# Output projection rewritten as a seven-product Strassen–Winograd block multiply, with merge, weight preparation and residual add reorganised around it

A Trainium2 kernel in Tile, reviewed for correctness before it was run.

## The reference

~~~python
import jax, jax.numpy as jnp
from jax import lax
import numpy as np
D_MODEL = 1024
BATCH = 1
SEQ = 512
DEPTH = 1
HEAD_DIM = 64
FOX_HEADS = 8
MOBA_HEADS = 8
FOX_WIDTH = FOX_HEADS * HEAD_DIM
MOBA_WIDTH = MOBA_HEADS * HEAD_DIM
ROPE_DIM = HEAD_DIM // 4
ROPE_THETA = 500000.0
FOX_Q_BLOCK = 128
FOX_FORGET_BIAS = 2.0
MOBA_BLOCK = 256
MOBA_TOPK = 3
MOBA_Q_CHUNK = 32
RMS_EPS = 1e-6
IN_SPLITS = (FOX_WIDTH, FOX_WIDTH, FOX_WIDTH, FOX_WIDTH,
             MOBA_WIDTH, MOBA_WIDTH, MOBA_WIDTH, MOBA_WIDTH,
             D_MODEL, D_MODEL, FOX_HEADS)
IN_WIDTH = 4 * FOX_WIDTH + 4 * MOBA_WIDTH + 2 * D_MODEL + FOX_HEADS
kernel_name = "fox_moba_gated_hybrid"
def rms_norm(x, g):
    xf = x.astype(jnp.float32)
    y = xf * lax.rsqrt(jnp.mean(xf * xf, axis=-1, keepdims=True) + RMS_EPS)
    return (y * g.astype(jnp.float32)).astype(x.dtype)
def split_cols(t, sizes):
    outs, off = [], 0
    for size in sizes:
        outs.append(t[..., off:off + size])
        off += size
    return outs
def to_heads(t, n_heads):
    b, s, _ = t.shape
    return t.reshape(b, s, n_heads, HEAD_DIM).transpose(0, 2, 1, 3)
def from_heads(t):
    b, h, s, d = t.shape
    return t.transpose(0, 2, 1, 3).reshape(b, s, h * d)
def partial_rope(t, positions):
    half = ROPE_DIM // 2
    inv_freq = ROPE_THETA ** (-jnp.arange(0, half, dtype=jnp.float32) * 2.0 / ROPE_DIM)
    ang = positions.astype(jnp.float32)[:, None] * inv_freq[None, :]
    cos, sin = jnp.cos(ang), jnp.sin(ang)
    tf = t.astype(jnp.float32)
    x1, x2, rest = tf[..., :half], tf[..., half:ROPE_DIM], tf[..., ROPE_DIM:]
    rot = jnp.concatenate([x1 * cos - x2 * sin, x2 * cos + x1 * sin, rest], axis=-1)
    return rot.astype(t.dtype)
def fox_attention(q, k, v, log_f):
    b, h, s, d = q.shape
    scale = d ** -0.5
    c = jnp.cumsum(log_f, axis=-1)
    kpos = jnp.arange(s)
    n_blocks = s // FOX_Q_BLOCK
    def one_block(i):
        start = i * FOX_Q_BLOCK
        qb = lax.dynamic_slice_in_dim(q, start, FOX_Q_BLOCK, axis=2)
        cb = lax.dynamic_slice_in_dim(c, start, FOX_Q_BLOCK, axis=2)
        logits = jnp.einsum("bhqd,bhkd->bhqk", qb, k).astype(jnp.float32) * scale
        logits = logits + cb[..., :, None] - c[..., None, :]
        qpos = start + jnp.arange(FOX_Q_BLOCK)
        logits = jnp.where(kpos[None, :] <= qpos[:, None], logits, -jnp.inf)
        p = jax.nn.softmax(logits, axis=-1)
        return jnp.einsum("bhqk,bhkd->bhqd", p.astype(v.dtype), v)
    out = lax.map(one_block, jnp.arange(n_blocks))
    return out.transpose(1, 2, 0, 3, 4).reshape(b, h, s, d)
def moba_attention(q, k, v):
    b, h, s, d = q.shape
    scale = d ** -0.5
    n_kb = -(-s // MOBA_BLOCK)
    s_pad = n_kb * MOBA_BLOCK
    pad = ((0, 0), (0, 0), (0, s_pad - s), (0, 0))
    q, k, v = jnp.pad(q, pad), jnp.pad(k, pad), jnp.pad(v, pad)
    kb = k.reshape(b, h, n_kb, MOBA_BLOCK, d)
    vb = v.reshape(b, h, n_kb, MOBA_BLOCK, d)
    k_mean = jnp.mean(kb.astype(jnp.float32), axis=3)
    n_sel = min(MOBA_TOPK, n_kb)
    blk_ids = jnp.arange(n_kb)
    b_ix = jnp.arange(b)[:, None, None, None]
    h_ix = jnp.arange(h)[None, :, None, None]
    n_chunks = s_pad // MOBA_Q_CHUNK
    def one_chunk(ci):
        start = ci * MOBA_Q_CHUNK
        own = start // MOBA_BLOCK
        qc = lax.dynamic_slice_in_dim(q, start, MOBA_Q_CHUNK, axis=2)
        gate = jnp.einsum("bhtd,bhnd->bhtn", qc.astype(jnp.float32), k_mean)
        gate = jnp.where(blk_ids < own, gate, -jnp.inf)
        _, sel = lax.top_k(gate, n_sel)
        valid = sel < own
        k_sel = kb[b_ix, h_ix, sel]
        v_sel = vb[b_ix, h_ix, sel]
        s_sel = jnp.einsum("bhtd,bhtnld->bhtnl", qc, k_sel).astype(jnp.float32) * scale
        s_sel = jnp.where(valid[..., None], s_sel, -jnp.inf)
        s_sel = s_sel.reshape(b, h, MOBA_Q_CHUNK, n_sel * MOBA_BLOCK)
        k_own = lax.dynamic_index_in_dim(kb, own, axis=2, keepdims=False)
        v_own = lax.dynamic_index_in_dim(vb, own, axis=2, keepdims=False)
        s_own = jnp.einsum("bhtd,bhld->bhtl", qc, k_own).astype(jnp.float32) * scale
        qpos = start + jnp.arange(MOBA_Q_CHUNK)
        kpos = own * MOBA_BLOCK + jnp.arange(MOBA_BLOCK)
        s_own = jnp.where(kpos[None, :] <= qpos[:, None], s_own, -jnp.inf)
        p = jax.nn.softmax(jnp.concatenate([s_sel, s_own], axis=-1), axis=-1).astype(v.dtype)
        p_sel = p[..., :n_sel * MOBA_BLOCK].reshape(b, h, MOBA_Q_CHUNK, n_sel, MOBA_BLOCK)
        p_own = p[..., n_sel * MOBA_BLOCK:]
        return (jnp.einsum("bhtnl,bhtnld->bhtd", p_sel, v_sel)
                + jnp.einsum("bhtl,bhld->bhtd", p_own, v_own))
    out = lax.map(one_chunk, jnp.arange(n_chunks))
    out = out.transpose(1, 2, 0, 3, 4).reshape(b, h, s_pad, d)
    return out[:, :, :s]
def setup_inputs(seed: int = 0) -> dict:
    key = jax.random.key(seed)
    ks = jax.random.split(key, 12)
    f32 = jnp.float32
    x = jax.random.normal(ks[0], (BATCH, SEQ, D_MODEL), f32)
    norm_g = 1.0 + 0.02 * jax.random.normal(ks[1], (DEPTH, D_MODEL), f32)
    w_in = jax.random.normal(ks[2], (DEPTH, D_MODEL, IN_WIDTH), f32) * D_MODEL ** -0.5
    b_f = FOX_FORGET_BIAS + 0.1 * jax.random.normal(ks[3], (DEPTH, FOX_HEADS), f32)
    b_gate = 0.02 * jax.random.normal(ks[4], (DEPTH, 2, D_MODEL), f32)
    fox_q_g = 1.0 + 0.02 * jax.random.normal(ks[5], (DEPTH, HEAD_DIM), f32)
    fox_k_g = 1.0 + 0.02 * jax.random.normal(ks[6], (DEPTH, HEAD_DIM), f32)
    moba_q_g = 1.0 + 0.02 * jax.random.normal(ks[7], (DEPTH, HEAD_DIM), f32)
    moba_k_g = 1.0 + 0.02 * jax.random.normal(ks[8], (DEPTH, HEAD_DIM), f32)
    w_fox = jax.random.normal(ks[9], (DEPTH, FOX_WIDTH, D_MODEL), f32) * FOX_WIDTH ** -0.5
    w_moba = jax.random.normal(ks[10], (DEPTH, MOBA_WIDTH, D_MODEL), f32) * MOBA_WIDTH ** -0.5
    w_out = jax.random.normal(ks[11], (DEPTH, D_MODEL, D_MODEL), f32) * D_MODEL ** -0.5
    return {"x": x, "norm_g": norm_g, "w_in": w_in, "b_f": b_f, "b_gate": b_gate,
            "fox_q_g": fox_q_g, "fox_k_g": fox_k_g, "moba_q_g": moba_q_g,
            "moba_k_g": moba_k_g, "w_fox": w_fox, "w_moba": w_moba, "w_out": w_out}
def reference(x, norm_g, w_in, b_f, b_gate, fox_q_g, fox_k_g, moba_q_g, moba_k_g,
              w_fox, w_moba, w_out):
    seq = x.shape[1]
    positions = jnp.arange(seq, dtype=jnp.int32)
    for layer in range(DEPTH):
        h = rms_norm(x, norm_g[layer])
        proj = h @ w_in[layer]
        fq, fk, fv, fz, mq, mk, mv, mz, ga, gb, fl = split_cols(proj, IN_SPLITS)
        q = rms_norm(to_heads(fq, FOX_HEADS), fox_q_g[layer])
        k = rms_norm(to_heads(fk, FOX_HEADS), fox_k_g[layer])
        v = to_heads(fv, FOX_HEADS)
        log_f = jax.nn.log_sigmoid((fl + b_f[layer]).astype(jnp.float32)).transpose(0, 2, 1)
        y_fox = from_heads(fox_attention(q, k, v, log_f)) * jax.nn.silu(fz)
        q = partial_rope(rms_norm(to_heads(mq, MOBA_HEADS), moba_q_g[layer]), positions)
        k = partial_rope(rms_norm(to_heads(mk, MOBA_HEADS), moba_k_g[layer]), positions)
        v = to_heads(mv, MOBA_HEADS)
        y_moba = from_heads(moba_attention(q, k, v)) * jax.nn.silu(mz)
        merged = (jax.nn.sigmoid(ga + b_gate[layer, 0]) * (y_fox @ w_fox[layer])
                  + jax.nn.sigmoid(gb + b_gate[layer, 1]) * (y_moba @ w_moba[layer]))
        x = x + merged @ w_out[layer]
    return x
_drawn_inputs = setup_inputs
def setup_inputs(seed=0):
    import zlib
    import numpy as np
    out = dict(_drawn_inputs(seed))
    spreads = {}
    factors = {'norm_g': 8.0,
     'b_f': 6.431,
     'b_gate': 8.0,
     'fox_q_g': 8.0,
     'fox_k_g': 8.0,
     'moba_q_g': 8.0,
     'moba_k_g': 8.0}
    for name, (base, spread) in spreads.items():
        noise = np.random.default_rng([zlib.crc32(name.encode()), seed]).standard_normal(out[name].shape)
        drawn = base * np.exp(spread * noise) if base else spread * noise
        out[name] = __import__('jax').numpy.asarray(drawn.astype(out[name].dtype))
    for name, factor in factors.items():
        out[name] = (out[name] * factor).astype(out[name].dtype)
    return out
~~~

## The kernel before

This version passed the check below.

Parts that the change does not touch are left out, as marked.

~~~python
from contextlib import ExitStack
import concourse.bass as bass
import concourse.tile as tile
from concourse import mybir
from concourse._compat import with_exitstack
F32 = mybir.dt.float32
F32R = mybir.dt.float32r
AF = mybir.ActivationFunctionType
OP = mybir.AluOpType
AX = mybir.AxisListType
P = 128
S = 512
D = 1024
NT = S // P
KT = D // P
HD = 64
CW = 256
EPS = 1e-6
NEG = -3.0e38
WARM = 8
WR = 4
C_NG, C_BG, C_FQ, C_FK, C_MQ, C_MK, C_BF, C_GQ, C_GK, C_END = 0, 8, 24, 25, 26, 27, 28, 36, 52, 68
@with_exitstack
def fox_moba_kernel(ctx: ExitStack, tc, xT, x, w_in, w_fl, w_fox, w_moba, w_out, cst, rope, out):
    nc = tc.nc
    V, A, G, T = nc.vector, nc.scalar, nc.gpsimd, nc.tensor
    con = ctx.enter_context(tc.tile_pool(name="con", bufs=1))
    sb = ctx.enter_context(tc.tile_pool(name="sb", bufs=1))
    dr = ctx.enter_context(tc.tile_pool(name="dr", bufs=1, space=bass.MemoryType.DRAM))
    ps = ctx.enter_context(tc.tile_pool(name="ps", bufs=1, space=bass.MemoryType.PSUM))
    stage = {}
    def enter(name):
        if stage:
            stage.pop("guard").__exit__(None, None, None)
        stage["guard"] = tc.tile_pool(name=name, bufs=1, reuse_waits="tile")
        stage["pool"] = stage["guard"].__enter__()
    def t2(tag, bufs, name, shape=(P, 512), dt=F32):
        pool = stage["pool"] if tag in ("qs", "pt", "pc", "ys") else sb
        return pool.tile(list(shape), dt, name=name, tag=tag, bufs=bufs)
    def pst(tag, bufs, name):
        return ps.tile([P, 512], F32, name=name, tag=tag, bufs=bufs)
    def pj(name):
        return pst("pj", 2, name)
    def tp(name):
        return pst("tp", 3, name)
    XT, RAW = {}, {}
    def first_loads():
        def xt(eng, k):
            XT[k] = t2("y", 15, f"xt{k}")
            eng.dma_start(out=XT[k], in_=xT[:, k, :])
        def w(k0, k1):
            hf = k0 // 4
            if hf not in RAW:
                RAW[hf] = sb.tile([P, 4, CW], F32, name=f"wr_fqa{hf}", tag="wr", bufs=WR)
            nc.sync.dma_start(out=RAW[hf][:, k0 - 4 * hf:k1 - 4 * hf], in_=w_in[0, :, k0:k1, :])
        nc.scalar.dma_start(out=cs, in_=cst)
        w(0, 1)
        xt(nc.sync, 0)
        w(1, 2)
        xt(nc.sync, 1)
        w(2, 4)
        xt(nc.sync, 2)
        xt(nc.sync, 3)
        w(4, 8)
        for k in range(4, KT):
            xt(nc.sync, k)
    cs = con.tile([P, C_END], F32, name="cs")
    rp = con.tile([P, NT, 32], F32, name="rp")
    wfl = con.tile([P, KT, 8], F32, name="wfl")
    def col(c, n=1):
        return cs[:, c:c + n]
    ident = con.tile([P, P], F32, name="ident")
    triU = con.tile([P, P], F32, name="triU")
    ones = con.tile([P, P], F32, name="ones")
    mask = con.tile([P, 512], F32, name="mask")
    enter("start")
    first_loads()
    wsc = t2("u", 4, "wsc", (P, 2))
    V.memset(wsc, 0.0)
    A.activation(wsc, wsc, AF.Square)
    warm = t2("u", 4, "warm", dt=F32R)
    V.memset(warm.bitcast(F32), 0.0)
    wps = pst("tp", 3, "warm_ps")
    for i in range(WARM):
        T.matmul(wps, warm[:, :P], warm, start=True, stop=True)
    G.memset(ones, 1.0)
    G.affine_select(ident, ones, pattern=[[1, P]], compare_op=OP.is_equal, fill=0.0,
                    base=0, channel_multiplier=-1)
    G.affine_select(triU, ones, pattern=[[1, P]], compare_op=OP.is_ge, fill=0.0,
                    base=0, channel_multiplier=-1)
    G.memset(mask, 0.0)
    G.affine_select(mask[:, 384:512], mask[:, 384:512], pattern=[[-1, P]], compare_op=OP.is_ge,
                    fill=NEG, base=0, channel_multiplier=1)
    Gh = con.tile([P, KT, S], F32R, name="Gh")
    Gl = con.tile([P, KT, S], F32R, name="Gl")
    Z = {}
    def split_x(*ks):
        for k in ks:
            xt = XT[k]
            zh, zl = Z[k] = [stage["pool"].tile([P, S], F32R, name=f"Z{hl}{k}") for hl in "hl"]
            A.activation(zh, xt, AF.Copy, scale=col(C_NG + k))
            V.scalar_tensor_tensor(zl, xt, col(C_NG + k), zh.bitcast(F32), op0=OP.mult, op1=OP.subtract)
    chunks = {}
    def split(src, n, name, half=False):
        hi = sb.tile([P, 4, 264], F32R, name=f"wh_{name}", tag="wh", bufs=4)
        lo = sb.tile([P, 4, 264], F32R, name=f"wl_{name}", tag="wl", bufs=4)
        A.activation(hi[:, :, 0:n], src, AF.Copy)
        for eng, q in ((V, slice(0, 2)), (G, slice(2, 4))) if half else ((V, slice(0, 4)),):
            eng.tensor_tensor(out=lo[:, q, 0:n], in0=src[:, q], in1=hi[:, q, 0:n].bitcast(F32), op=OP.subtract)
        return hi, lo
    def load_fl(name, c0, hf):
        raw = sb.tile([P, 4, CW], F32, name=f"wr_{name}{hf}", tag="qk", bufs=4)
        nc.sync.dma_start(out=raw, in_=w_in[c0 // CW, :, 4 * hf:4 * hf + 4, :])
        hi, lo = split(raw, CW, f"{name}{hf}")
        f = wfl[:, 4 * hf:4 * hf + 4, :]
        A.activation(hi[:, :, CW:264], f, AF.Copy)
        V.tensor_tensor(out=lo[:, :, CW:264], in0=f, in1=hi[:, :, CW:264].bitcast(F32), op=OP.subtract)
        chunks.setdefault(name, []).append((hi, lo))
    def first_split(hf, between):
        raw = RAW[hf]
        hi = sb.tile([P, 4, 264], F32R, name=f"wh_fqa{hf}", tag="wh", bufs=4)
        lo = sb.tile([P, 4, 264], F32R, name=f"wl_fqa{hf}", tag="wl", bufs=4)
        for q, xs in enumerate(between):
            k = slice(2 * q, 2 * q + 2) if hf else slice(max(q, 2 * q - 2), max(q + 1, 2 * q))
            if hf == 0 and q < 2:
                V.tensor_copy(hi[:, k, :CW], raw[:, k])
            else:
                A.activation(hi[:, k, :CW], raw[:, k], AF.Copy)
            V.tensor_tensor(out=lo[:, k, :CW], in0=raw[:, k], in1=hi[:, k, :CW].bitcast(F32), op=OP.subtract)
            split_x(*xs)
        chunks.setdefault("fqa", []).append((hi, lo))
    COLS = {}
    off = 0
    for nm in ("fq", "fk", "fv", "fz", "mq", "mk", "mv", "mz"):
        for hfn in ("a", "b"):
            COLS[nm + hfn] = off
            off += CW
    for nm in ("ga", "gb"):
        for i in range(4):
            COLS[f"{nm}{i}"] = off
            off += CW
    HALF = [False]
    loads, preps, first_prep = [], [], {}
    done = {"loads": 0, "preps": 0}
    def pump(i):
        while True:
            j = done["loads"]
            if j < len(loads) and (j < WR or loads[j - WR][1] < done["preps"]):
                loads[j][0]()
                done["loads"] += 1
            elif done["preps"] < len(preps) and done["preps"] <= i + 3:
                preps[done["preps"]]()
                done["preps"] += 1
            else:
                return
    def stream(name):
        first_prep[name] = len(preps)
        if name[0] == "G":
            group(name)
            return
        w, n, cnt = ((w_fox, int(name[2]), 1) if name[:2] == "wf" else (w_moba, int(name[2]), 1) if name[:2] == "wm"
                     else (w_out, int(name[2]), 2) if name[:2] == "wo" else (w_in, COLS[name] // CW, 2))
        for hf in range(cnt):
            raw = {}
            def load(hf=hf, raw=raw):
                raw[0] = sb.tile([P, 4, CW], F32, name=f"wr_{name}{hf}", tag="wr", bufs=WR)
                nc.sync.dma_start(out=raw[0], in_=w[n, :, 4 * hf:4 * hf + 4, :])
            def prep(hf=hf, raw=raw):
                chunks.setdefault(name, []).append(split(raw[0], CW, f"{name}{hf}", HALF[0] and name[1] in "qkvz"))
            loads.append((load, len(preps)))
            preps.append(prep)
    ms2 = con.tile([P, NT, 2], F32, name="ms2")
    mm = con.tile([P, NT], F32, name="mm")
    r = con.tile([P, NT], F32, name="r")
    e2 = con.tile([P, NT], F32, name="e2")
    mh = con.tile([P, 8], F32, name="mh")
    def x_stats():
        G.memset(mh, -0.5)
        for t in range(NT):
            for hf in range(2):
                xt = t2("y", 15, f"x{t}{hf}")
                nc.sync.dma_start(out=xt, in_=x[t * P:(t + 1) * P, hf * 512:(hf + 1) * 512])
                j = t2("u", 4, "junk")
                A.activation(j, xt, AF.Square, accum_out=ms2[:, t, hf:hf + 1])
        V.tensor_add(mm, ms2[:, :, 0], ms2[:, :, 1])
        V.tensor_scalar(mm, mm, 1.0 / D, EPS, op0=OP.mult, op1=OP.add)
        V.tensor_scalar(e2, mm, EPS, None, op0=OP.mult)
        G.tensor_tensor(out=r, in0=mm, in1=mh[:, :NT], op=OP.pow)
    rbc = con.tile([P, S], F32, name="rbc")
    def norm_row():
        p = pst("lg", 2, "p_rbc")
        for t in range(NT):
            T.transpose(p[:, t * P:(t + 1) * P], r[:, t:t + 1].to_broadcast([P, P]), ident)
        A.activation(rbc, p, AF.Copy)
    def normalise(*ks):
        for k in ks:
            V.scalar_tensor_tensor(XT[k], XT[k], col(C_NG + k), rbc, op0=OP.mult, op1=OP.mult)
            A.activation(Gh[:, k, :], XT[k], AF.Copy)
            V.tensor_tensor(out=Gl[:, k, :], in0=XT[k], in1=Gh[:, k, :].bitcast(F32), op=OP.subtract)
    HT = S // 2
    S_dram = [dr.tile([4, P, 4, HT], F32, name=f"s_dram{hl}") for hl in "hl"]
    S_AT = {"S3": 0, "S2": 1, "S1": 2, "S4": 3}
    SB = []
    def make_sums(k):
        def tl(tag, dt=F32):
            return t2("y", 15, f"sum_{tag}", dt=dt)
        a, b = XT[k], XT[k + 4]
        out = []
        f0, f1 = tl("sf"), tl("sf")
        s3, s2, s1, s4 = f0[:, 0:HT], f0[:, HT:S], f1[:, 0:HT], f1[:, HT:S]
        for o, x, y, op in ((s3, a[:, 0:HT], a[:, HT:S], OP.subtract), (s1, a[:, HT:S], b[:, HT:S], OP.add),
                            (s2, s1, a[:, 0:HT], OP.subtract), (s4, b[:, 0:HT], s2, OP.subtract)):
            V.tensor_tensor(out=o, in0=x, in1=y, op=op)
        for i, f in enumerate((f0, f1)):
            hl = [tl("sh", F32R), tl("sl", F32R)]
            A.activation(hl[0], f, AF.Copy)
            V.tensor_tensor(out=hl[1], in0=f, in1=hl[0].bitcast(F32), op=OP.subtract)
            out.extend((d[2 * i:2 * i + 2, :, k, :].rearrange("s p t -> p s t"),
                        t.bitcast(F32).rearrange("p (s t) -> p s t", t=HT)) for d, t in zip(S_dram, hl))
        def store():
            for d, t in out:
                A.dma_start(out=d, in_=t)
        return store
    def load_sums():
        for i in range(4):
            SB.append([stage["pool"].tile([P, 4, HT], F32R, name=f"S{i}{hl}") for hl in "hl"])
            for d, t in zip(S_dram, SB[i]):
                nc.gpsimd.dma_start(out=t.bitcast(F32), in_=d[i])
    def left(what, k):
        if what[0] == "S":
            return [x[:, k] for x in SB[S_AT[what]]]
        t, kk = int(what[1]) - 1, 4 * (int(what[2]) - 1) + k
        return [x[:, kk, t * HT:(t + 1) * HT] for x in (Gh, Gl)]
    QN, VT = {}, {}
    xf = con.tile([P, NT, 8], F32, name="xf")
    def mm3(o, pairs, lo_first=False):
        n = len(pairs)
        for i, (a, b) in enumerate(pairs):
            T.matmul(o, a, b, start=(i == 0), stop=(i == n - 1))
    def unit_mm(p, name, t, hfs=(0, 1), first=True, last=True):
        n = 264 if name == "fka" else CW
        for hf in hfs:
            hi, lo = chunks[name][hf]
            for k in range(4):
                kk = 4 * hf + k
                st = slice(t * P, (t + 1) * P)
                T.matmul(p[:, :n], Gh[:, kk, st], hi[:, k, :n], start=(kk == 0), stop=False)
                T.matmul(p[:, :n], Gh[:, kk, st], lo[:, k, :n], start=False, stop=False)
                T.matmul(p[:, :n], Gl[:, kk, st], hi[:, k, :n], start=False, stop=(kk == KT - 1))
    def evac_qk(p, name, t):
        if name not in QN:
            QN[name] = sb.tile([P, NT, CW], F32, name=f"qn_{name}", tag="qk", bufs=4)
        A.activation(QN[name][:, t, :], p[:, :CW], AF.Copy)
        if name == "fka":
            V.scalar_tensor_tensor(xf[:, t, :], p[:, CW:264], r[:, t:t + 1], col(C_BF, 8),
                                   op0=OP.mult, op1=OP.add)
        if t % 2:
            norm_qk(name, slice(t - 1, t + 1))
            if name[0] == "m":
                do_rope(name, slice(t - 1, t + 1))
    def norm_qk(name, ts):
        qn = QN[name][:, ts, :]
        sq = t2("u", 4, "sq", (P, 2, CW))
        ss = sb.tile([P, 2, 4], F32, name="ss", tag="ss", bufs=4)
        ff = sb.tile([P, 2, 4], F32, name="ff", tag="ff", bufs=4)
        A.activation(sq, qn, AF.Square)
        V.tensor_reduce(out=ss, in_=sq.rearrange("p t (h d) -> p t h d", d=HD), axis=AX.X, op=OP.add)
        if name in ("fqa", "fka"):
            V.scalar_tensor_tensor(ss, ss, 1.0 / HD, e2[:, ts, None].to_broadcast([P, 2, 4]), op0=OP.mult, op1=OP.add)
        else:
            V.tensor_scalar(ss, ss, 1.0 / HD, EPS, op0=OP.mult, op1=OP.add)
        f2 = ff.rearrange("p t h -> p (t h)")
        G.tensor_tensor(out=f2, in0=ss.rearrange("p t h -> p (t h)"), in1=mh, op=OP.pow)
        q3 = qn.rearrange("p t (h d) -> p (t h) d", d=HD)
        G.tensor_tensor(out=q3, in0=q3, in1=f2[:, :, None].to_broadcast([P, 8, HD]), op=OP.mult)
    def evac_v(p, name, t):
        if name not in VT:
            VT[name] = sb.tile([P, NT, 4, P], F32R, name=f"v_{name}", tag="v", bufs=2)
        v = VT[name]
        pv = p[:, :CW].rearrange("p (h d) -> p h d", d=HD)
        A.activation(v[:, t, :, 0:HD], pv, AF.Copy)
        V.tensor_tensor(out=v[:, t, :, HD:P], in0=pv, in1=v[:, t, :, 0:HD].bitcast(F32), op=OP.subtract)
    CA = {}
    def rope_tables():
        nc.sync.dma_start(out=rp, in_=rope)
        for nm, c in (("mq", C_GQ), ("mk", C_GK)):
            tab = con.tile([P, NT, 32], F32, name=f"tab_{nm}")
# ... lines 288 to 295 left out
    def do_rope(name, ts):
        qn = QN[name][:, ts, :].rearrange("p t (h d) -> p t h d", d=HD)
        tab = CA[name[:2]]
        ra = stage["pool"].tile([P, 2, 4, 16], F32, name="ra", tag="ra", bufs=2)
        rb = stage["pool"].tile([P, 2, 4, 16], F32, name="rb", tag="rb", bufs=1)
# ... lines 301 to 319 left out
    def unit(name, t):
        def go():
            p = pj(f"pj_{name}{t}")
            unit_mm(p, name, t)
# ... lines 324 to 338 left out
    ZS = {}
    def unit_z(name, c):
        def go():
            p = (tp if name == "fzb" else pj)(f"pz_{name}{c}")
            tr_mm(p, name, c)
# ... lines 344 to 354 left out
    LR = con.tile([64, S], F32R, name="LR")
    KLt, Q2t = {}, {}
    def zero_kl():
        for o in range(2):
            Q2t[o] = stage["pool"].tile([P, S], F32R, name=f"Q2{o}")
        for b in range(2):
            for o in range(2):
                KLt.setdefault(o, []).append(stage["pool"].tile([P, S], F32R, name=f"KL{o}{b}"))
# ... lines 363 to 366 left out
    FG = []
    def forget_exp():
        f2 = xf.rearrange("p t h -> p (t h)")
        FG.extend(stage["pool"].tile([P, NT * 8], F32, name=f"fg_{i}") for i in range(7))
# ... lines 371 to 374 left out
    def forget():
# ... lines 376 to 378 left out
        pre = stage["pool"].tile([P, NT, 8], F32, name="fg_pre")
# ... lines 380 to 396 left out
        c8 = stage["pool"].tile([P, NT, 8], F32, name="c8")
        ch = stage["pool"].tile([P, NT, 8], F32R, name="ch")
        cl = stage["pool"].tile([P, NT, 8], F32R, name="cl")
# ... lines 400 to 418 left out
    Y = {}
    mkn = con.tile([P, 16, 4], F32, name="negm")
    rs = con.tile([P, 16, 4], F32, name="rsum")
    ri = con.tile([P, 16, 4], F32, name="rinv")
    R_dram = dr.tile([16, NT, P], F32, name="r_dram")
    def attn_group(br, half, gq, gk):
# ... lines 425 to 429 left out
        def Tr(pr):
            def go():
                pq, pk = tp("p_qT"), tp("p_kT")
                for t in range(NT):
# ... lines 434 to 459 left out
        def Aa(h):
            def go():
# ... lines 462 to 464 left out
                for i in range(NT):
# ... lines 466 to 470 left out
                    pt = stage["pool"].tile([P, n], F32, name=f"p{i}", tag=f"p{i}", bufs=2)
# ... lines 472 to 485 left out
        def sums_out(pr):
# ... lines 487 to 489 left out
            rt = sb.tile([8, P], F32, name="rinv_t", tag="rinv_t", bufs=1)
            A.activation(rt, p[:8, :P], AF.Copy, scale=0.5)
            A.dma_start(out=R_dram[h0:h0 + 2].rearrange("h t p -> (h t) p"), in_=rt)
        def sums_in(pr):
            if last and pr:
                return
            rb = st["r", pr] = stage["pool"].tile([P, S], F32, name="rinv_bc", tag="rinv_bc", bufs=1)
# ... lines 497 to 499 left out
        def Bb(h):
            def go():
                pts, vt = st[h], VT[f"{br}v{half}"]
                o = h % 2
                pv = pst("pv", 1, "pv")
                def blk(dst, i, j):
                    T.transpose(dst, pts[i][:, j * P:(j + 1) * P], ident)
                def spl(p, n):
# ... lines 508 to 512 left out
                    return hi, lo
                def pvm(j, hl, c0, n, start, stop):
                    T.matmul(pv[:, P * j:P * j + n], vt[:, j, h, :], hl[0][:, c0:c0 + n], start=start, stop=False)
                    T.matmul(pv[:, P * j:P * j + n], vt[:, j, h, :], hl[1][:, c0:c0 + n], start=False, stop=stop)
# ... lines 517 to 546 left out
        def Yp(pr):
            def go():
                y = st["y", pr]
                gp = 2 * (half == "b") + pr
                yh = t2("y", 15, f"yh{br}{gp}", dt=F32R)
                yl = t2("y", 15, f"yl{br}{gp}", dt=F32R)
                if last and pr:
                    zr, rb = ZS[br, gp], pst("lg", 2, "p_rinv")
                    h0 = hb + 2 * pr
                    rw = t2("u", 4, "rinv_w")
                    for o in range(2):
                        G.tensor_scalar(rw.rearrange("p (t o d) -> p t o d", o=2, d=HD)[:, :, o, :],
# ... lines 559 to 565 left out
                V.tensor_tensor(out=y, in0=y, in1=zr, op=OP.mult)
                A.activation(yh, y, AF.Copy)
                V.tensor_tensor(out=yl, in0=y, in1=yh.bitcast(F32), op=OP.subtract)
                Y[br, gp] = (yh, yl)
            return go
        return ([Tr(0)], [Aa(0), Aa(1), Tr(1), Bb(0), Aa(2), Bb(1), Yp(0), Aa(3)], [Bb(2), Bb(3)], [Yp(1)])
    FS, MG = {}, {}
    def br_mm(p, name, br, c):
        hi, lo = chunks[name][0]
        cc = slice(c * P, (c + 1) * P)
        for k in range(4):
            yh, yl = Y[br, k]
            T.matmul(p, hi[:, k, cc], yh, start=(k == 0), stop=False)
            T.matmul(p, hi[:, k, cc], yl, start=False, stop=False)
            T.matmul(p, lo[:, k, cc], yh, start=False, stop=(k == 3))
    def unit_f(i, c):
        def go():
            j = 2 * i + c
            p = pj(f"pf{j}")
            br_mm(p, f"wf{i}", "f", c)
            if j == 0:
                f = sb.tile([P, 4, S], F32, name="f03", tag="v", bufs=2)
                FS[0], FS[1] = f[:, 0:2, :], f[:, 2:4, :]
            elif j in (4, 6):
                FS[j // 2] = sb.tile([P, 2, S], F32, name=f"f{j}", tag="qk", bufs=4)
            A.activation(FS[i][:, c, :], p, AF.Copy)
        return go
    SG = {}
    PRODUCTS = (("A11", 1), ("S3", 3), ("A12", 2), ("S2", 1), ("S1", 1), ("A22", 3), ("S4", 1))
    groups = {}
    def group(name):
        ga, i = name[1] == "A", int(name[2])
        wa, wb = (f"g{'a' if ga else 'b'}{i}", f"g{'a' if ga else 'b'}{i + 2}")
        st = {}
        R, B = {}, {}
        base = len(preps)
        def sub(o, a, b):
            V.tensor_tensor(out=o, in0=a, in1=b, op=OP.subtract)
        def load(key, nm, hf):
            def go():
                R[key] = sb.tile([P, 4, CW], F32, name=f"wr_{nm}{hf}", tag="wr", bufs=WR)
                nc.sync.dma_start(out=R[key], in_=w_in[COLS[nm] // CW, :, 4 * hf:4 * hf + 4, :])
            return go
        def prep(n):
            def go():
                if n == 1:
                    sub(R["11"], R["12"], R["11"])
                    sub(R["12"], R["22"], R["12"])
                elif n == 3:
                    sub(R["12"], R["22"], R["11"])
                elif n == 5:
                    sub(R["21"], R["21"], R["12"])
                key = ("11", "12", "21", "12", "11", "21", "22")[n]
                B[n] = split(R[key], CW, f"{name}{n}")
            return go
        for key, nm, hf, last in (("11", wa, 0, 4), ("12", wb, 0, 5), ("22", wb, 1, 6), ("21", wa, 1, 5)):
            loads.append((load(key, nm, hf), base + last))
        preps.extend(prep(n) for n in range(7))
        def product(n):
            what, b = PRODUCTS[n]
            if n < 3:
                st[b] = pst(("pj", "tp", "tp")[b - 1], (2, 3, 3)[b - 1], f"pb{b}_{name}")
            p = st[b]
            hi, lo = B[n]
            for c in range(2):
                o = p[:, c * HT:(c + 1) * HT]
                cc = slice(c * P, (c + 1) * P)
                for k in range(4):
                    lh, ll = left(what, k)
                    T.matmul(o, hi[:, k, cc], lh, start=(n < 3 and c == 0 and k == 0), stop=False,
                             skip_group_check=True)
                    T.matmul(o, hi[:, k, cc], ll, start=False, stop=False, skip_group_check=True)
                    T.matmul(o, lo[:, k, cc], lh, start=False, stop=(k == 3), skip_group_check=True)
        def two(a):
            return a.rearrange("p (c t) -> p c t", t=HT)
        def keep(n, b):
            st["e", n] = stage["pool"].tile([P, S], F32, name=f"e{n}_{name}", tag="e", bufs=3)
            A.activation(st["e", n], st[b], AF.Copy)
        def add(u, half, n, b):
            V.tensor_tensor(out=u[:, :, half * HT:(half + 1) * HT], in0=two(st[b]), in1=two(st["e", n]), op=OP.add)
        def evac(n):
            if n == 0:
                if ga or i == 0:
                    u = [sb.tile([P, 2, S], F32, name=f"u{name}{q}", tag="qk", bufs=4) for q in range(2)]
                else:
                    v4 = sb.tile([P, 4, S], F32, name=f"u{name}", tag="v", bufs=2)
                    u = [v4[:, 0:2, :], v4[:, 2:4, :]]
                st["u"] = u
                keep(1, 1)
            elif n == 1:
                keep(3, 3)
            elif n == 2:
                add(st["u"][0], 0, 1, 2)
            elif n == 3:
                keep(2, 1)
            elif n == 4:
                add(st["u"][1], 1, 3, 1)
            elif n == 5:
                add(st["u"][0], 1, 2, 3)
                finish(0)
            else:
                finish(1)
        def finish(q):
            u, j0 = st["u"][q], 2 * i + 4 * q
            bg = C_BG + (0 if ga else 8)
            for c in range(2):
                if q == 0:
                    A.activation(u[:, c, :], u[:, c, :], AF.Sigmoid, bias=col(bg + j0 + c))
                else:
                    A.activation(u[:, c, 0:HT], two(st[1])[:, c, :], AF.Sigmoid, bias=col(bg + j0 + c))
                    A.activation(u[:, c, HT:S], u[:, c, HT:S], AF.Sigmoid, bias=col(bg + j0 + c))
            if ga:
                f = FS[j0 // 2]
                V.tensor_tensor(out=f, in0=u, in1=f, op=OP.mult)
            else:
                SG[j0 // 2] = u
        def unit(n):
            def go():
                product(n)
                evac(n)
            return go
        groups[name] = [unit(n) for n in range(7)]
    def unit_m(i, c):
        def go():
            j = 2 * i + c
            p = pj(f"pm{j}")
            br_mm(p, f"wm{i}", "m", c)
            u = SG[i][:, c, :]
            V.tensor_tensor(out=u, in0=p, in1=u, op=OP.mult)
            V.tensor_tensor(out=u, in0=u, in1=FS[i][:, c, :], op=OP.add)
            if i % 2:
                mh_, ml_ = (stage["pool"].tile([P, S], F32R, name=f"mg{hl}{j}", tag="mg", bufs=8) for hl in "hl")
            else:
                mh_, ml_ = (t2("y", 15, f"mg{hl}{j}", dt=F32R) for hl in "hl")
            A.activation(mh_, u, AF.Copy)
            V.tensor_tensor(out=ml_, in0=u, in1=mh_.bitcast(F32), op=OP.subtract)
            MG[j] = (mh_, ml_)
        return go
    def first_o():
        banks = [pst(tg, 2, f"po0_{i}") for i, tg in enumerate(("pj", "pj", "lg", "lg"))]
        for kk in range(KT):
            hi, lo = chunks["wo0"][kk // 4]
            gh, gl = MG[kk]
            k = kk % 4
            for t in range(NT):
                st = slice(t * P, (t + 1) * P)
                T.matmul(banks[t][:, :CW], gh[:, st], hi[:, k, :CW], start=(kk == 0), stop=False)
                T.matmul(banks[t][:, :CW], gh[:, st], lo[:, k, :CW], start=False, stop=False)
                T.matmul(banks[t][:, :CW], gl[:, st], hi[:, k, :CW], start=False, stop=(kk == KT - 1))
        for t in range(NT):
            out_o(banks[t], 0, t)
    def unit_o(n, t):
        def go():
            p = pj(f"po{n}{t}")
            st = slice(t * P, (t + 1) * P)
            for hf in range(2):
                hi, lo = chunks[f"wo{n}"][hf]
                for k in range(4):
                    kk = 4 * hf + k
                    gh, gl = MG[kk]
                    T.matmul(p[:, :CW], gh[:, st], hi[:, k, :CW], start=(kk == 0), stop=False)
                    T.matmul(p[:, :CW], gh[:, st], lo[:, k, :CW], start=False, stop=False)
                    T.matmul(p[:, :CW], gl[:, st], hi[:, k, :CW], start=False, stop=(kk == KT - 1))
            out_o(p, n, t)
        return go
    def out_o(p, n, t):
        xr = t2("pt", 4, "xr")[:, :CW]
        nc.sync.dma_start(out=xr, in_=x[t * P:(t + 1) * P, n * CW:(n + 1) * CW])
        o = t2("u", 4, "ot")
        V.tensor_tensor(out=o[:, :CW], in0=p[:, :CW], in1=xr, op=OP.add)
        nc.scalar.dma_start(out=out[t * P:(t + 1) * P, n * CW:(n + 1) * CW], in_=o[:, :CW])
    order = ["fqa", "fka", "fza", "fzb", "fva", "fqb", "fkb", "fvb", "mqa", "mka", "mva", "mza", "mqb", "mkb", "mvb", "mzb", "wf0", "wf1", "wf2", "wf3",
             "GA0", "GA1", "GB0", "wm0", "wm2",
             "GB1", "wm1", "wm3", "wo0", "wo1", "wo2", "wo3"]
    for nm in order[2:]:
        stream(nm)
    def units(name):
        k = name[:2]
        if k[0] == "G":
            return groups[name]
        if k == "wf":
            return [unit_f(int(name[2]), c) for c in range(2)]
        if k == "wm":
            return [unit_m(int(name[2]), c) for c in range(2)]
        if k == "wo":
            return [unit_o(int(name[2]), t) for t in range(4)]
        if k[1] == "z":
            return [unit_z(name, c) for c in range(2)]
        return [unit(name, t) for t in range(4)]
    def filler(names):
        res = []
        for nm in names:
            for n, u in enumerate(units(nm)):
                def go(i=first_prep[nm] + (n if nm[0] == "G" else 0), u=u):
                    pump(i)
                    u()
                res.append(go)
        return res
    def last_on(engine):
        return next(i for i in reversed(nc.cur_bb.bb.instructions) if i.engine == engine)
    def inter(a, b):
        n, m = len(a), len(b)
        ia = ib = 0
        while ia < n or ib < m:
            if ib >= m or (ia < n and ia * m <= ib * n):
                a[ia]()
                ia += 1
            else:
                b[ib]()
                ib += 1
    def seq(names):
        for u in filler(names):
            u()
    first_split(0, ((0,), (1, 2), (3, 4)))
    first_split(1, ((5, 6), (7,)))
    nc.sync.dma_start(out=wfl, in_=w_fl)
    load_fl("fka", COLS["fka"], 0)
    load_fl("fka", COLS["fka"], 1)
    b1 = first_qk("fqa", (("pj", 2), ("pj", 2), ("lg", 2), ("lg", 2)))
    b2 = first_qk("fka", (("tp", 3), ("tp", 3), ("tp", 3), ("pv", 1)))
    x_stats()
    for t in range(NT):
# ... lines 788 to 791 left out
    norm_row()
    pump(0)
    fz = filler(["fza", "fzb"])
    for k, u in enumerate(fz):
        u()
        if k < 3:
            normalise(*range(3 * k, min(3 * k + 3, 8)))
    forget()
    seq(["fva"])
    enter("attention")
    zero_kl()
# ... lines 803 to 809 left out
    for n in range(4):
        nxt = []
        def following(n=n, nxt=nxt):
            br, half, cq, ck = plan[n + 1][:4]
            if n == 1:
                moba_begin()
            nxt.extend(attn_group(br, half, col(cq), col(ck)))
            nxt[0][0]()
        fill = filler(plan[n][4])
        if n == 0:
            for k in range(4):
                store = []
                at = 3 * k + 5
                def with_sums(u=fill[at], k=k, store=store):
                    u()
                    with tc.issue_after(last_on(mybir.EngineType.DVE)):
                        store.append(make_sums(k))
                def with_store(u=fill[at + 1], store=store):
                    u()
                    store[0]()
                fill[at], fill[at + 1] = with_sums, with_store
        inter(body + ([following] if n < 3 else []) + tail, fill)
        if n < 3:
            body, tail = nxt[1][:1] + gate + nxt[1][1:], nxt[2]
            gate = nxt[3]
    seq(["wf3"])
    enter("gates")
    load_sums()
    fill = filler(["GA0", "GA1", "GB0"])
    for n, u in enumerate(fill):
        u()
        if n == 2:
            gate[0]()
    seq(["wm0", "wm2", "GB1"])
    enter("end")
    seq(["wm1", "wm3"])
    pump(first_prep["wo0"])
    first_o()
    seq(["wo1", "wo2", "wo3"])
    stage.pop("guard").__exit__(None, None, None)
def _layout(inputs):
    import numpy as np
    f = np.float32
    a = {k: np.asarray(v) for k, v in inputs.items()}
    x = a["x"].reshape(S, D)
    w_in = a["w_in"].reshape(D, -1)
    cst = np.zeros((P, C_END), f)
    cst[:, C_NG:C_NG + 8] = a["norm_g"].reshape(KT, P).T
    cst[:, C_BG:C_BG + 16] = a["b_gate"].reshape(16, P).T
    cst[:, C_FQ] = np.tile(a["fox_q_g"].reshape(HD), 2)
    cst[:, C_FK] = np.tile(a["fox_k_g"].reshape(HD), 2)
    for c, cg, nm in ((C_MQ, C_GQ, "moba_q_g"), (C_MK, C_GK, "moba_k_g")):
        g = a[nm].reshape(HD)
        cst[:, c] = np.tile(np.concatenate([np.ones(16, f), g[16:]]), 2)
        cst[:, cg:cg + 16] = g[None, :16]
    cst[:, C_BF:C_BF + 8] = a["b_f"].reshape(1, 8)
    inv = (f(500000.0) ** (-np.arange(0, 8, dtype=f) * f(2.0) / f(16))).astype(f)
    ang = (np.arange(S, dtype=f)[:, None] * inv[None, :]).astype(f)
    cos, sin = np.cos(ang).astype(f), np.sin(ang).astype(f)
    tab = np.concatenate([cos, cos, -sin, sin], axis=1)
    rope = tab.reshape(NT, P, 32).transpose(1, 0, 2)
    def pack(w):
        k, n = w.shape[0] // P, w.shape[1] // CW
        return w.reshape(k, P, n, CW).transpose(2, 1, 0, 3)
    d = {
        "xT": x.T.reshape(KT, P, S).transpose(1, 0, 2), "x": x, "w_in": pack(w_in[:, :6144]),
        "w_fl": w_in[:, 6144:6152].reshape(KT, P, 8).transpose(1, 0, 2),
        "w_fox": pack(a["w_fox"].reshape(512, D)), "w_moba": pack(a["w_moba"].reshape(512, D)),
        "w_out": pack(a["w_out"].reshape(D, D)), "cst": cst, "rope": rope,
    }
    return {k: np.ascontiguousarray(v) for k, v in d.items()}
_OUTS = [((S, D), "float32")]
def kernel(**inputs):
    import numpy as _np
    import concourse.bacc as _bacc
    import concourse.tile as _tile
    from concourse import mybir as _mybir
    from concourse.bass_utils import run_bass_kernel_spmd as _run
    nc = _bacc.Bacc("TRN2", target_bir_lowering=False, num_devices=1)
    arrays, args = {}, []
    for name, a in _layout(inputs).items():
        arrays[f"in_{name}_dram"] = a
        args.append(nc.dram_tensor(f"in_{name}_dram", a.shape, _mybir.dt.from_np(a.dtype), kind="ExternalInput").ap())
    for i, (shape, dtype) in enumerate(_OUTS):
        dt = _mybir.dt.from_np(_np.dtype(dtype))
        args.append(nc.dram_tensor(f"out_{i}_dram", shape, dt, kind="ExternalOutput").ap())
    with _tile.TileContext(nc, schedule_with_timeline_sim=True) as tc:
        fox_moba_kernel(tc, *args)
    r = _run(nc, [arrays], core_ids=[0])
    return r.results[0]["out_0_dram"].reshape(1, S, D)
~~~

## The change

The change replaces the direct output projection (four column chunks, each with three hi/lo matmuls per k-tile) by Winograd's seven block products over a 2x2 split of `merged` and `w_out`. Activation sums S1 to S4 are built from `SG` and stored as hi/lo pairs in the spent `Gh`/`Gl`. Weight sums T1 to T4 are formed in place in the raw weight tiles. Accumulating GpSimd DMAs take over the fox/moba merge add (except for `i == 3`), two of the weight differences and the residual add. Preparation is interleaved with the last merge units to keep TensorE fed.

~~~diff
--- before.py
+++ after.py
@@ -157,10 +157,13 @@
         first_prep[name] = len(preps)
         if name[0] == "G":
             group(name)
             return
+        if name == "WO":
+            group_o()
+            return
         w, n, cnt = ((w_fox, int(name[2]), 1) if name[:2] == "wf" else (w_moba, int(name[2]), 1) if name[:2] == "wm"
-                     else (w_out, int(name[2]), 2) if name[:2] == "wo" else (w_in, COLS[name] // CW, 2))
+                     else (w_in, COLS[name] // CW, 2))
         for hf in range(cnt):
             raw = {}
             def load(hf=hf, raw=raw):
                 raw[0] = sb.tile([P, 4, CW], F32, name=f"wr_{name}{hf}", tag="wr", bufs=WR)
@@ -686,58 +689,153 @@
             return go
         groups[name] = [unit(n) for n in range(7)]
     def unit_m(i, c):
         def go():
+            merge_a(i, c)
+            merge_b(i, c)
+        return go
+    def merge_a(i, c):
+        if True:
             j = 2 * i + c
             p = pj(f"pm{j}")
             br_mm(p, f"wm{i}", "m", c)
             u = SG[i][:, c, :]
             V.tensor_tensor(out=u, in0=p, in1=u, op=OP.mult)
-            V.tensor_tensor(out=u, in0=u, in1=FS[i][:, c, :], op=OP.add)
-            if i % 2:
-                mh_, ml_ = (stage["pool"].tile([P, S], F32R, name=f"mg{hl}{j}", tag="mg", bufs=8) for hl in "hl")
+            if i == 3:
+                V.tensor_tensor(out=u, in0=u, in1=FS[i][:, c, :], op=OP.add)
             else:
-                mh_, ml_ = (t2("y", 15, f"mg{hl}{j}", dt=F32R) for hl in "hl")
-            A.activation(mh_, u, AF.Copy)
-            V.tensor_tensor(out=ml_, in0=u, in1=mh_.bitcast(F32), op=OP.subtract)
+                G.dma_start(out=u, in_=FS[i][:, c, :], accum_op=OP.add)
+    def merge_b(i, c):
+        if True:
+            j = 2 * i + c
+            u = SG[i][:, c, :]
+            n = HT if j < 4 else S
+            tiles = [stage["pool"].tile([P, S], F32R, name=f"mg{j}{q}", tag="mg", bufs=6) if i % 2
+                     else t2("y", 15, f"mg{j}{q}", dt=F32R) for q in range(n // HT)]
+            mh_, ml_ = (tiles[0][:, 0:HT], tiles[0][:, HT:S]) if j < 4 else tiles
+            A.activation(mh_, u[:, 0:n], AF.Copy)
+            V.tensor_tensor(out=ml_, in0=u[:, 0:n], in1=mh_.bitcast(F32), op=OP.subtract)
             MG[j] = (mh_, ml_)
-        return go
-    def first_o():
-        banks = [pst(tg, 2, f"po0_{i}") for i, tg in enumerate(("pj", "pj", "lg", "lg"))]
-        for kk in range(KT):
-            hi, lo = chunks["wo0"][kk // 4]
-            gh, gl = MG[kk]
-            k = kk % 4
-            for t in range(NT):
-                st = slice(t * P, (t + 1) * P)
-                T.matmul(banks[t][:, :CW], gh[:, st], hi[:, k, :CW], start=(kk == 0), stop=False)
-                T.matmul(banks[t][:, :CW], gh[:, st], lo[:, k, :CW], start=False, stop=False)
-                T.matmul(banks[t][:, :CW], gl[:, st], hi[:, k, :CW], start=False, stop=(kk == KT - 1))
-        for t in range(NT):
-            out_o(banks[t], 0, t)
-    def unit_o(n, t):
-        def go():
-            p = pj(f"po{n}{t}")
-            st = slice(t * P, (t + 1) * P)
-            for hf in range(2):
-                hi, lo = chunks[f"wo{n}"][hf]
+    O_AT = {"S3": (0, HT), "S1": (0, 0), "S2": (4, 0), "S4": (4, HT)}
+    def so(what, hl):
+        k, c = O_AT[what]
+        return (Gh, Gl)[hl][:, k:k + 4, c:c + HT]
+    SF = {}
+    def sum_o(m, what):
+        a, b = SG[m], SG[m + 2]
+        x, y, op = {"S1": (a[:, :, HT:S], b[:, :, HT:S], OP.add), "S2": (SF.get((m, "S1")), a[:, :, 0:HT], OP.subtract),
+                    "S4": (b[:, :, 0:HT], SF.get((m, "S2")), OP.subtract),
+                    "S3": (a[:, :, 0:HT], a[:, :, HT:S], OP.subtract)}[what]
+        f = SF[m, what] = stage["pool"].tile([P, S], F32, name=f"so_{what}{m}", tag="sf", bufs=4).rearrange("p (k t) -> p k t", t=HT)
+        V.tensor_tensor(out=f, in0=x, in1=y, op=op)
+    def parts_o(m, what):
+        f = SF[m, what]
+        hi, lo = (so(what, q)[:, 2 * m:2 * m + 2, :] for q in range(2))
+        A.activation(hi, f, AF.Copy)
+        V.tensor_tensor(out=lo, in0=f, in1=hi.bitcast(F32), op=OP.subtract)
+    O_PRODUCTS = (("A11", "11", 1), ("A12", "21", 2), ("S4", "22", 4), ("S3", "T3", 3), ("S2", "T2", 1),
+                  ("S1", "T1", 1), ("A22", "T4", 3))
+    def group_o():
+        R, B, b, e = {}, {}, {}, {}
+        base = len(preps)
+        def src(key, c):
+            k0, n0 = 4 * (int(key[0]) - 1) + 2 * c, 2 * (int(key[1]) - 1)
+            return w_out[n0:n0 + 2, :, k0:k0 + 2, :].rearrange("n p k c -> p n (k c)")
+        def wide(t):
+            return t.rearrange("p a b -> p (a b)")[:, 0:1024]
+        def dst(key, c):
+            return wide(R[key, c]).rearrange("p (n k) -> p n k", n=2)
+        def load(key, c, pool=sb):
+            tag, bufs = ("wr", WR) if pool is sb else ("wx", 4)
+            R[key, c] = pool.tile([P, 4, CW], F32, name=f"wr_o{key}{c}", tag=tag, bufs=bufs)
+            nc.sync.dma_start(out=dst(key, c), in_=src(key, c))
+        def minus(key, c, plus):
+            A.activation(R[key, c], R[key, c], AF.Copy, scale=-1.0)
+            G.dma_start(out=dst(key, c), in_=src(plus, c), accum_op=OP.add)
+        def sub(key, c, x, y):
+            V.tensor_tensor(out=wide(R[key, c]), in0=wide(R[x, c]), in1=wide(R[y, c]), op=OP.subtract)
+        def prep(n, c):
+            def go():
+                key = ("11", "21", "22", "12", "22", "11", "21")[n]
+                if (n, c) == (2, 0):
+                    hi, lo = (stage["pool"].tile([P, 4, CW], F32R, name=f"w{q}_o{n}{c}") for q in "hl")
+                else:
+                    hi, lo = (sb.tile([P, 4, 264], F32R, name=f"w{q}_o{n}{c}", tag=f"w{q}", bufs=4) for q in "hl")
+                A.activation(wide(hi), wide(R[key, c]), AF.Copy)
+                V.tensor_tensor(out=wide(lo), in0=wide(R[key, c]), in1=wide(hi).bitcast(F32), op=OP.subtract)
+                B[n, c] = [wide(t).rearrange("p (n k c) -> p n k c", n=2, c=CW) for t in (hi, lo)]
+                if n == 0:
+                    minus("11", c, "12")
+            return go
+        for key in ("11", "21"):
+            for c in range(2):
+                loads.append((lambda key=key, c=c: load(key, c), base + 13))
+        groups["prep"] = lambda n, cs=(0, 1): [prep(n, c)() for c in cs]
+        def late_loads():
+            for key in ("22", "12"):
+                for c in range(2):
+                    load(key, c, stage["pool"])
+            for c in range(2):
+                minus("12", c, "22")
+        def left_o(what, k, t):
+            if what[0] == "S":
+                return [so(what, q)[:, k, t * P:(t + 1) * P] for q in range(2)]
+            t0 = HT * (int(what[1]) - 1) + t * P
+            return [z[:, t0:t0 + P] for z in MG[4 * (int(what[2]) - 1) + k]]
+        def product(n):
+            what, _, at = O_PRODUCTS[n]
+            new = at not in b
+            if new:
+                b[at] = [pst(tg, nb, f"po{at}{t}") for t, (tg, nb) in enumerate(
+                    {1: (("lg", 2), ("lg", 2)), 2: (("tp", 3), ("tp", 3)), 3: (("pj", 2), ("pj", 2)),
+                     4: (("tp", 3), ("pv", 1))}[at])]
+            for t in range(2):
+                o = b[at][t].rearrange("p (n c) -> p n c", n=2)
                 for k in range(4):
-                    kk = 4 * hf + k
-                    gh, gl = MG[kk]
-                    T.matmul(p[:, :CW], gh[:, st], hi[:, k, :CW], start=(kk == 0), stop=False)
-                    T.matmul(p[:, :CW], gh[:, st], lo[:, k, :CW], start=False, stop=False)
-                    T.matmul(p[:, :CW], gl[:, st], hi[:, k, :CW], start=False, stop=(kk == KT - 1))
-            out_o(p, n, t)
-        return go
-    def out_o(p, n, t):
-        xr = t2("pt", 4, "xr")[:, :CW]
-        nc.sync.dma_start(out=xr, in_=x[t * P:(t + 1) * P, n * CW:(n + 1) * CW])
-        o = t2("u", 4, "ot")
-        V.tensor_tensor(out=o[:, :CW], in0=p[:, :CW], in1=xr, op=OP.add)
-        nc.scalar.dma_start(out=out[t * P:(t + 1) * P, n * CW:(n + 1) * CW], in_=o[:, :CW])
+                    hi, lo = B[n, k // 2]
+                    gh, gl = left_o(what, k, t)
+                    r = k % 2
+                    T.matmul(o, gh, hi[:, :, r, :], start=(new and k == 0), stop=False, skip_group_check=True)
+                    T.matmul(o, gh, lo[:, :, r, :], start=False, stop=False, skip_group_check=True)
+                    T.matmul(o, gl, hi[:, :, r, :], start=False, stop=(k == 3), skip_group_check=True)
+        def keep(at, tq, cq):
+            e[at] = sb.tile([P, 2, S], F32, name=f"eo{at}", tag="qk", bufs=4)
+            for t in range(2):
+                A.activation(e[at][:, t, :], b[at][t], AF.Copy)
+                t0 = tq * HT + t * P
+                G.dma_start(out=e[at][:, t, :], in_=x[t0:t0 + P, cq * 512:(cq + 1) * 512], accum_op=OP.add)
+        def result(bb, ee, tq, cq, parts=1):
+            for t in range(2):
+                o = t2("u", 4, "ot")
+                t0 = tq * HT + t * P
+                n = 512 // (parts if t else 1)
+                for c in range(0, 512, n):
+                    V.tensor_tensor(out=o[:, c:c + n], in0=b[bb][t][:, c:c + n], in1=e[ee][:, t, c:c + n], op=OP.add)
+                    eng = nc.scalar if c == 0 else nc.sync
+                    eng.dma_start(out=out[t0:t0 + P, cq * 512 + c:cq * 512 + c + n], in_=o[:, c:c + n])
+        def evac(n):
+            if n == 0:
+                keep(1, 0, 0)
+            elif n == 1:
+                result(2, 1, 0, 0)
+            elif n == 2:
+                keep(4, 0, 1)
+            elif n == 3:
+                keep(3, 1, 1)
+            elif n == 4:
+                b[6] = b[1]
+                keep(6, 1, 0)
+            elif n == 5:
+                pass
+            else:
+                result(3, 6, 1, 0, 2)
+        groups["out"] = result
+        groups["product"], groups["evac"] = product, evac
+        groups["sub"] = lambda *key: [sub(key[0], c, *key[1:]) for c in range(2)]
+        groups["WO"] = late_loads
     order = ["fqa", "fka", "fza", "fzb", "fva", "fqb", "fkb", "fvb", "mqa", "mka", "mva", "mza", "mqb", "mkb", "mvb", "mzb", "wf0", "wf1", "wf2", "wf3",
              "GA0", "GA1", "GB0", "wm0", "wm2",
-             "GB1", "wm1", "wm3", "wo0", "wo1", "wo2", "wo3"]
+             "GB1", "wm1", "wm3", "WO"]
     for nm in order[2:]:
         stream(nm)
     def units(name):
         k = name[:2]
@@ -745,11 +843,10 @@
             return groups[name]
         if k == "wf":
             return [unit_f(int(name[2]), c) for c in range(2)]
         if k == "wm":
-            return [unit_m(int(name[2]), c) for c in range(2)]
-        if k == "wo":
-            return [unit_o(int(name[2]), t) for t in range(4)]
+            i = int(name[2])
+            return [unit_m(i, c) if i % 2 == 0 else (lambda c=c: merge_a(i, c)) for c in range(2)]
         if k[1] == "z":
             return [unit_z(name, c) for c in range(2)]
         return [unit(name, t) for t in range(4)]
     def filler(names):
@@ -841,12 +938,65 @@
         if n == 2:
             gate[0]()
     seq(["wm0", "wm2", "GB1"])
     enter("end")
-    seq(["wm1", "wm3"])
-    pump(first_prep["wo0"])
-    first_o()
-    seq(["wo1", "wo2", "wo3"])
+    groups["WO"]()
+    prep, product, evac, sub, result = (groups[k] for k in ("prep", "product", "evac", "sub", "out"))
+    def behind():
+        return tc.issue_after(last_on(mybir.EngineType.DVE))
+    m1, m3 = filler(["wm1"]), filler(["wm3"])
+    if True:
+        m1[0]()
+        prep(0)
+        m1[1]()
+        for what in ("S1", "S2", "S4", "S3"):
+            sum_o(0, what)
+        merge_b(1, 0)
+        m3[0]()
+        parts_o(0, "S4")
+        parts_o(0, "S3")
+        merge_b(1, 1)
+        prep(1)
+        prep(2, (0,))
+        m3[1]()
+        parts_o(0, "S2")
+        parts_o(0, "S1")
+        pump(10 ** 6)
+        merge_b(3, 0)
+        product(0)
+        evac(0)
+        merge_b(3, 1)
+        for what in ("S1", "S2", "S4"):
+            sum_o(1, what)
+        with behind():
+            prep(2, (1,))
+        parts_o(1, "S4")
+        product(1)
+        sum_o(1, "S3")
+        parts_o(1, "S3")
+        prep(3)
+        product(2)
+        evac(2)
+        with behind():
+            sub("22", "22", "11")
+            parts_o(1, "S2")
+        evac(1)
+        prep(4)
+        product(3)
+        evac(3)
+        with behind():
+            parts_o(1, "S1")
+            prep(5)
+        product(4)
+        evac(4)
+        with behind():
+            sub("21", "21", "22")
+        prep(6)
+        product(5)
+        result(1, 4, 0, 1)
+        result(1, 3, 1, 1)
+        product(6)
+        evac(6)
     stage.pop("guard").__exit__(None, None, None)
 def _layout(inputs):
     import numpy as np
     f = np.float32
~~~

## The check

The check is the build for the chip, then a run in the instruction-level simulator with its race detector on. The run must end, and the outputs must be finite and agree with the reference within bounds. The ways it can end:

A. it passes
B. a data race: two accesses to the same memory (SBUF, PSUM or DRAM) that nothing orders, a PSUM bank conflict among them
C. a semaphore race: a wait that different increments can meet, or an increment or clear that is not ordered with a wait and can change what the wait sees
D. deadlock or hang: instructions wait on each other for ever, whether the build finds the cycle, the simulator stops, or the run times out
E. NaN or inf turns up in an output or on the way
F. wrong values: finite, but they differ from the reference by more than the check allows
G. a read of memory that was never written or still holds another tile's data, or an access out of bounds
H. the build refuses the kernel: no space, an operand or instruction that the hardware rules do not allow, or a check of the builder such as low-precision accumulation
I. the chip stops the program with an error

## The review, before the run

**Algebra.** With A = merged and B = w_out:
- `sum_o` gives S1=A21+A22, S2=S1−A11, S4=A12−S2 and S3=A11−A21.
- `minus("11", c, "12")` gives T1=B12−B11, and `minus("12", c, "22")` gives T3=B22−B12.
- `sub("22","22","11")` gives T2=B22−T1, and `sub("21","21","22")` gives T4=B21−T2.
- Results are C11=P1+P2, C12=(P1+S2T2+S1T1)+S4B22, C22=(P1+S2T2+S1T1)+S3T3 and C21=(S3T3+A22T4)+(P1+S2T2). These are the correct Winograd forms.
- Each `keep` adds the x block of the quadrant it later feeds, and the four `result` calls cover `out` once.

**In-place order.** `prep(2)` reads R22 before `sub("22",…)`. `prep(0)` reads R11 before its negation. `prep(1)` reads R21 before T4. All of this is tile-tracked.

**Layouts.** `src` yields [P,2,512], the same shape as `dst`. `B[n,c]` is (n k c), and `hi[:, :, r, :]` is [P,2,256] against `o` [P,2,256], which is 512 fp32 and one bank. The `O_AT` quarters of `Gh`/`Gl` are disjoint. MG for j<4 holds tokens 0:256 only, and only A11 reads it. A22 uses the full-width MG[4..7]. The unused tail of the 264-wide tiles is never read.

**PSUM.** lg 2, tp 2+1, pv 1 and pj 2 make exactly eight banks. `start=(new and k == 0)` fires once per bank and covers all 512 columns. Later products into `b[1]` and `b[3]` use start=False over set bits. The Trainium skill's PSUM page allows a synchronised mid-group read, and the gate groups already do this. `keep` reads before the next product writes, so this is an ordinary WAR.

**Accumulating DMAs.** All are issued by `G.dma_start(... accum_op=OP.add)` in fp32. The DMA page requires GpSimd for accumulation. Each destination has a full earlier write (`A.activation` or the V multiply), so WAW orders them and the next reader waits on RAW. No two accumulates name the same bytes of one tile.

**Slots.**
- mg: 1+1+2+2 = 6 of 6.
- y: eight moba Y tiles plus 1+1+2+2 = 14 of 15. The old code wanted 16.
- sf: eight tiles over 4 slots; every `parts_o(0,·)` precedes `sum_o(1,·)`.
- qk: FS[2], FS[3], SG[0] and SG[2] are all dead before the `eo` tile that needs their slot.
- wr: all four late loads are issued by `pump` no later than `m1[0]`, so `prep(0)` finds its keys. `base + 13` gates nothing, since no load follows.
- wh/wl: at `prep(1)` the live tiles are wm3, o00, o01 and o10. Tile o11 is the fifth and must wait, likely for `m3[1]`, which comes later in the code. `m3[1]` needs only wm3, Y and a pj bank freed by `m1[1]`, and nothing behind o11, so the scheduler can run it first. The old sixteenth y tile needed the same deferral and built. Later on, o21 follows product 0, o30/o31 follow product 1, o40/o41 follow product 2, o50/o51 follow product 3 and o60/o61 follow product 4, each with at most four live.

**Ordering edges.** Every `behind()` points at an earlier DVE instruction, so it adds no backward edge.

**SBUF space.** The end pool is wx 16 + mg 12 + sf 8 + two 4 KiB weight tiles = 44 KiB. The visible con is about 42.6 KiB and the visible sb about 119.8 KiB. Against the roughly 208 KiB usable on the SBUF page, that leaves about 45.7 KiB. It fits if the omitted lines add little persistent space. This is the place that deserves the least trust, with the o11 slot second.

**Numerics.** Sums and differences are fp32, and the three-term hi/lo products are kept. S and T grow by roughly √2 to 2, a small multiple of fp32-level error. The gates already use the same scheme.

**Names.** The removed `wo` paths have no remaining caller. The outer `prep`, `product`, `evac`, `sub` and `result` do not shadow names that the nested functions need.

Chances: A 75%, B 4%, C 1%, D 5%, E 0.5%, F 4.5%, G 2%, H 7.5%, I 0.5%.

Forecast: A

## The result

The version passed the check. It also gave the right result on a Trainium2 chip.

## Why

The algebra comes out exactly. Bank `b[1]` holds P1 after `product(0)`, P1+S2T2 after `product(4)` and P1+S2T2+S1T1 after `product(5)`. The code takes a copy at each point it needs: `keep(1, 0, 0)` after the first and `keep(6, 1, 0)` after the second, and `result(1, ...)` reads the last twice. Each copy precedes the next product into that bank in the code, so Tile orders the ScalarE read before the matmul write. Had `evac(4)` stood after `product(5)`, `e[6]` would have carried S1T1 into C21 and given finite wrong values (not run).

Accumulation across products rests on `start=(new and k == 0)`. `new` is true only when the bank is first taken. That first matmul writes `[P,2,256]`, all 512 columns, so the bits are set everywhere before any later product adds. With `start=(k == 0)` alone, `product(4)` would have overwritten P1 (not run).

The weight tiles are changed in place, and each change follows the split that needs the old value:
- B11 is split in `prep(0)` before `minus("11", c, "12")` runs in the same function.
- `prep(2, (0,))` and `prep(2, (1,))` both precede `sub("22", "22", "11")`.
- `prep(1)` precedes `sub("21", "21", "22")`.
- `minus("12", c, "22")` adds B22 from DRAM, so the later change of the SBUF copy cannot reach it.

Moving `sub("22", ...)` above `prep(2, (1,))` would have fed T2 into half of S4·B22 (not run).

Each accumulating DMA adds onto bytes that were fully written before it. In `merge_a` the VectorE product writes `u`; in `keep` and `minus` a ScalarE copy writes the tile. The next reader waits for the DMA. No two of these DMAs name the same bytes of one tile: they go to different tiles or differ in `c` or `t`. The `eo` tiles do take the `qk` slots that `SG[0]` and `SG[2]` held, and there Tile's slot release orders the later tile's writes after the earlier tile's accesses.

The tightest slot is in the `wh`/`wl` tags, with four buffers each. After `prep(0)` and the first half of `prep(1)`, the live tiles are wm3, o00, o01 and o10. The second half of `prep(1)` writes o11. This is the waiter, and it stands earlier in the code than `m3[1]`, the last reader of wm3, which holds the slot. So o11 waits for work that comes later in the code. That work needs only wm3, the `Y` tiles and a `pj` bank freed by the multiply in `m1[1]`, none of which depends on o11. The scheduler may run it first, and the build found no cycle. An ordering edge that put the matmuls of `m3[1]` behind those of `product(1)` would have closed a ring, since `product(1)` reads `MG[7]`, which `merge_b(3, 1)` makes from what `m3[1]` writes (not run).

The other tags count out: `mg` 6 of 6, `y` 14 of 15, and `sf` four per half, with all of `parts_o(0, ·)` before the first `sum_o(1, ·)`. The banks come to exactly eight. The S tiles reuse `Gh`/`Gl` only after the last `GB1` product in the code.

SBUF space was accepted by the build. The margin of about 1.7 KiB is an estimate from the printed tiles, not a tool figure. The evidence is one passed check and a right result on a chip. It does not show the schedule chosen, how long o11 waited, the size of the numeric error, or any change in speed.

## On a chip

A simulator pass alone would leave open how accumulating DMAs behave on silicon, where each one reads its destination and writes it back later with nothing holding the bytes in between; this rests on the Trainium skill's page "DMA: Bandwidth & Descriptors". Here the version also gave the right result on a Trainium2 chip, so that question is closed for the run made, though nothing shown says how many runs there were.

## The review in hindsight

The forecast of A was right. The step that decided it was following o11 past the slot count: "`m3[1]` needs only wm3, Y and a pj bank freed by `m1[1]`, and nothing behind o11, so the scheduler can run it first." A count that stopped at five tiles in four slots would have forecast a deadlock. The comparison with the old sixteenth `y` tile helped too, since that version had the same kind of forward wait and passed.

The algebra was worked through product by product, including which partial sum each `keep` captures, and this closed the most likely route to wrong values.

The SBUF total was the weakest step. It left about 1.7 KiB by estimate, and the review said so and gave H the largest share after A. The build confirmed the fit but not the figure. No real flaw shows in the steps that carried the forecast.

## What to carry to other kernels

When a block algorithm accumulates several products in one PSUM bank, list what the bank holds after each product, check that every copy is taken at the right point, and check that the start flag fires once per accumulation, on the first matmul into the bank. When weights are rewritten in place, check that every reader of the old value comes first in the code. When a tile tag is one slot short, find the holder's last reader: under Tile a wait on later code need not be a deadlock if that reader needs nothing from the waiter, directly or through other work, and nothing from a later tile of the same tag.
